# A change to a kernel

A Trainium2 kernel in raw Bass. Each change is traced through the code before it is run; then its result is given, and at the end why.

## The inputs

From the reference program:

~~~python
D_MODEL = 2048
BATCH = 1
SEQ = 256
DEPTH = 1
DEC_BATCH = 1
DEC_SEQ = 64
PAST_LEN = 512
CHUNK = 64
Q_BLOCK = 128
EPS = 1e-6
NEG_INF = -1e30
D_FF = 5632
DA_HEADS = 8
DA_HALF = 64
DA_HEAD_DIM = 2 * DA_HALF
DA_WIDTH = DA_HEADS * DA_HEAD_DIM
MLA_HEADS = 8
Q_LORA = 512
KV_LORA = 256
QK_NOPE = 128
QK_ROPE = 64
QK_HEAD = QK_NOPE + QK_ROPE
V_HEAD = 128
MLA_WIDTH = MLA_HEADS * V_HEAD
MIX_WIDTH = DA_WIDTH + MLA_WIDTH
IN_COLS = 3 * DA_WIDTH + Q_LORA + KV_LORA + QK_ROPE
ROPE_THETA = 10000.0
kernel_name = "hymba_diffattn_mla_macaron_stream"
_drawn_inputs = setup_inputs
def setup_inputs(seed: int = 0) -> dict:
    key = jax.random.key(seed)
    ks = jax.random.split(key, 32)
    f32 = jnp.float32
    L = DEPTH
    def nrm(k, shape, scale=1.0):
        return jax.random.normal(k, shape, f32) * scale
    def gain(k, n):
        return 1.0 + 0.05 * nrm(k, (L, n))
    return {
        "x_prompt": nrm(ks[0], (BATCH, SEQ, D_MODEL)),
        "x_sample": nrm(ks[1], (DEC_BATCH, DEC_SEQ, D_MODEL)),
        "cache_da_k": nrm(ks[2], (L, DEC_BATCH, PAST_LEN, DA_HEADS, DA_HEAD_DIM)),
        "cache_da_v": nrm(ks[3], (L, DEC_BATCH, PAST_LEN, DA_HEADS, DA_HEAD_DIM)),
        "cache_mla_ckv": nrm(ks[4], (L, DEC_BATCH, PAST_LEN, KV_LORA)),
        "cache_mla_krope": nrm(ks[5], (L, DEC_BATCH, PAST_LEN, QK_ROPE)),
        "ffn1_norm": gain(ks[6], D_MODEL),
        "ffn1_w_gate": nrm(ks[7], (L, D_MODEL, D_FF), D_MODEL ** -0.5),
        "ffn1_w_up": nrm(ks[8], (L, D_MODEL, D_FF), D_MODEL ** -0.5),
        "ffn1_w_down": nrm(ks[9], (L, D_FF, D_MODEL), D_FF ** -0.5),
        "mix_norm": gain(ks[10], D_MODEL),
        "w_in": nrm(ks[11], (L, D_MODEL, IN_COLS), D_MODEL ** -0.5),
        "da_lambda_q1": nrm(ks[12], (L, DA_HALF), 0.1),
        "da_lambda_k1": nrm(ks[13], (L, DA_HALF), 0.1),
        "da_lambda_q2": nrm(ks[14], (L, DA_HALF), 0.1),
        "da_lambda_k2": nrm(ks[15], (L, DA_HALF), 0.1),
        "da_subln": gain(ks[16], DA_HEAD_DIM),
        "mla_q_norm": gain(ks[17], Q_LORA),
        "mla_w_uq": nrm(ks[18], (L, Q_LORA, MLA_HEADS * QK_HEAD), Q_LORA ** -0.5),
        "mla_kv_norm": gain(ks[19], KV_LORA),
        "mla_w_ukv": nrm(ks[20], (L, KV_LORA, MLA_HEADS * (QK_NOPE + V_HEAD)), KV_LORA ** -0.5),
        "w_out": nrm(ks[21], (L, MIX_WIDTH, D_MODEL), MIX_WIDTH ** -0.5),
        "ffn2_norm": gain(ks[22], D_MODEL),
        "ffn2_w_gate": nrm(ks[23], (L, D_MODEL, D_FF), D_MODEL ** -0.5),
        "ffn2_w_up": nrm(ks[24], (L, D_MODEL, D_FF), D_MODEL ** -0.5),
        "ffn2_w_down": nrm(ks[25], (L, D_FF, D_MODEL), D_FF ** -0.5),
        "final_norm": 1.0 + 0.05 * nrm(ks[26], (D_MODEL,)),
    }
def setup_inputs(seed=0):
    import zlib
    import numpy as np
    out = dict(_drawn_inputs(seed))
    spreads = {}
    factors = {'cache_mla_krope': 2.711, 'da_lambda_q2': 8.0, 'mla_q_norm': 8.0, 'ffn2_norm': 3.25}
    for name, (base, spread) in spreads.items():
        noise = np.random.default_rng([zlib.crc32(name.encode()), seed]).standard_normal(out[name].shape)
        drawn = base * np.exp(spread * noise) if base else spread * noise
        out[name] = jnp.asarray(drawn.astype(out[name].dtype))
    for name, factor in factors.items():
        out[name] = (out[name] * factor).astype(out[name].dtype)
    return out
~~~

## The kernel

This version passes the check below. Parts that the changes do not touch are left out, as marked.

~~~python
from contextlib import ExitStack
import numpy as np
import concourse.bass as bass
from concourse import mybir
F32 = mybir.dt.float32
F32R = mybir.dt.float32r
ALU = mybir.AluOpType
ACT = mybir.ActivationFunctionType
AX_X = mybir.AxisListType.X
P = 128
D = 2048
KT = D // P
SEQ = 256
DEC = 64
T = SEQ + DEC
PAST = 512
CHUNK = 64
KEYS = PAST + DEC
F = 5632
UC = 512
# ... lines 21 to 26 left out
KVL = 256
ROPE = 64
QKH = DH + ROPE
# ... lines 30 to 36 stand in the diff
BIG = 1e30
SLOPES = [2.0 ** (-8.0 * (i + 1) / HEADS) for i in range(HEADS)]
HB = 4
RAW_SLOTS = 4
SPLIT_SLOTS = 2
TOK = [(0, P), (P, P), (SEQ, DEC)]
NTOK = T + PAST
Y_JOBS = [(j, t, r0, rows) for j in range(4) for t, (r0, rows) in enumerate(TOK)]
C_ID, C_STACK, C_SWAP = 0, 128, 192
C_COS, C_SIN, C_DIST, C_DISTS, C_ALL = 320, 640, 960, 1344, 1920
G_F1, G_MIX, G_F2, G_FIN, G_SUB, G_Q, G_KV, G_ALL = 0, 16, 32, 48, 64, 65, 69, 71
FFN_UNITS, FFN_GROUPS = 12 * PARTS, 6 * PARTS
# ... lines 49 to 57 left out
GR_Z = FFN_GROUPS
GR_OA = GR_Z + 8
# ... lines 60 to 68 left out
Z_TILE = [3, 0, 1, 2]
W_ALL = 15488
X_TOK, S_ROWS, S_LROWS = 0, 11904, 12032
# ... lines 72 to 78 stand in the diff
M_SQ2, M_CCT, M_CCKV, M_CKR, M_RT = 7168, 8704, 9728, 12608, 13120
M_WUKT, M_OLAT = M_P, M_AT + 768
M_CNEW, M_CTNEW = 8192, 8320
# ... lines 82 to 89 left out
def build(nc, x_prompt, x_sample, cache_k, cache_v, cache_ckv, cache_kr,
# ... lines 91 to 93 left out
          y_prompt, y_sample, k_prompt, v_prompt, ckv_prompt, kr_prompt,
          k_sample, v_sample, ckv_sample, kr_sample):
    ctx = ExitStack()
    with ctx:
        def sb(name, shape, dt):
            return ctx.enter_context(nc.sbuf_tensor(name, shape, dt))
        def sem(name):
            return ctx.enter_context(nc.semaphore(name))
# ... lines 102 to 109 left out
        work = sb("work", [P, W_ALL], F32)
# ... lines 111 to 119 left out
        ps = ctx.enter_context(nc.psum_tensor("ps", [P, 8, 512], F32))
        ident = tab[:, C_ID:C_ID + P]
# ... lines 122 to 132 left out
        ck_in = sem("ck_in")
# ... lines 134 to 141 left out
        drained = sem("drained")
# ... lines 143 to 153 left out
        mov_lo_done = sem("mov_lo_done")
# ... lines 155 to 163 left out
        up_tile = sem("up_tile")
        h_tile = sem("h_tile")
        h_hi_done = sem("h_hi_done")
# ... lines 167 to 172 stand in the diff
        biased = sem("biased")
        max_ready = sem("max_ready")
        exp_done = sem("exp_done")
        rows_ready = sem("rows_ready")
        prompt_ready = sem("prompt_ready")
        at_ready = sem("at_ready")
# ... lines 179 to 204 left out
        k_stored = sem("k_stored")
        v_stored = sem("v_stored")
# ... lines 207 to 226 left out
        def wk(at, n, rows=slice(0, P)):
            return work[rows, at:at + n]
        def wk3(at, a, b, rows=slice(0, P)):
            return work[rows, at:at + a * b].rearrange("p (a b) -> p a b", a=a)
        def p_at(h):
            return D_P3 if h % HB == HB - 1 else D_P + DPW * (h % 2)
        def x_part(q, t):
            r0, rows = TOK[t]
            cols = slice(UC * q, UC * q + UC)
            return x_prompt[0, r0:r0 + rows, cols] if t < 2 else x_sample[0, :, cols]
        def x_tokens(q, t):
            return wk(X_TOK + t * D + UC * q, UC, slice(0, TOK[t][1]))
        def x_bank(j):
            return 4 + j % 4
        def y_rows(n):
            j, t, r0, rows = Y_JOBS[n]
            return (y_prompt[0, r0:r0 + rows, UC * j:UC * j + UC] if t < 2
                    else y_sample[0, :, UC * j:UC * j + UC])
        def y_tokens(n):
            j, t, r0, rows = Y_JOBS[n]
            return wk(Y_TOK + t * D + UC * j, UC, slice(0, rows))
# ... lines 248 to 254 left out
        def half_free(g):
            return g - 1
        def scores_half(hf):
# ... lines 258 to 265 stand in the diff
                return n - JOB_CTOK
            hb, j = (n - JOB_KV) // JOB_HB, (n - JOB_KV) % JOB_HB
            return (4, 5, 6, 7, 3)[j] if j < J_K[2] else turned_half(HEADS + 2 * hb) + (0, 1, 2, 0)[j - J_K[2]]
# ... lines 269 to 287 left out
        def score_seg(at, width, b=0):
            if at >= 768:
                return ps[:, b + 2:b + 4, :].rearrange("p a b -> p (a b)")[:, at - 768:at - 768 + width]
# ... lines 291 to 296 stand in the diff
            def load(n, i, src, width=UC):
                if n >= RAW_SLOTS:
                    sp.wait_ge(lo_done, n - RAW_SLOTS + 1 + 12 * i)
                if n - RAW_SLOTS in U_UKV:
                    sp.wait_ge(job_ready, JOB_KV + JOB_HB * U_UKV.index(n - RAW_SLOTS) + J_UKT[1] + 1)
                dst = raw[:, n % RAW_SLOTS, :].rearrange("p (k c) -> p k c", k=UK)[:, :, 0:width]
                sp.dma_start(dst, src).then_inc(raw_in[n % RAW_SLOTS], 16)
            sp.dma_start(tab[:, 0:C_STACK], table[:, 0:C_STACK]).then_inc(id_in, 16)
            def x_load(q):
                for t in range(3):
                    sp.dma_start(x_tokens(q, t), x_part(q, t)).then_inc(x_in[q] if q else x_first[t], 16)
            def ffn_loads(u0, gate, up, down):
                if u0 == 0:
                    x_load(0)
                    for k in range(UK):
                        sp.dma_start(raw[:, 0, UC * k:UC * k + UC], gate[0, P * k:P * k + P, 0:UC]
# ... lines 313 to 321 left out
                if u0 == 0:
                    sp.dma_start(tab[:, C_STACK:C_ALL], table[:, C_STACK:C_ALL]).then_inc(tab_in, 16)
                with sp.Fori(0, PARTS - 1) as i:
# ... lines 325 to 333 left out
            def z_loads(z):
                for q in range(4):
                    n = U_Z + 4 * z + q
                    if z in (3, 6):
                        sp.wait_ge(lo_done, n - RAW_SLOTS + 1)
                        c = Z_COLS[z] + P * Z_TILE[q]
                        sp.dma_start(raw[:, n % RAW_SLOTS, :].rearrange("p (k c) -> p k c", k=KT),
                                     w_in[0, :, c:c + P].rearrange("(k p) c -> p k c", p=P)
# ... lines 342 to 349 stand in the diff
                n = U_UKV[hb]
                sp.wait_ge(lo_done, n - RAW_SLOTS + 1)
                sp.dma_start(raw[:, n % RAW_SLOTS, :].rearrange("p (k c) -> p k c", k=2),
# ... lines 353 to 358 left out
            for j in range(3):
                n = U_UQ + j
                sp.wait_ge(lo_done, n - RAW_SLOTS + 1)
                for k in range(UK):
# ... lines 363 to 366 left out
                    else:
                        dst = dst.rearrange("p (h c) -> p h c", c=DH)
                        src = uq[:, k, HB * (j - 1):HB * j, 0:DH]
                    sp.dma_start(dst, src).then_inc(raw_in[n % RAW_SLOTS], 16)
            for q in range(2):
                out_load(U_OA2 + q, q, 2)
            sp.wait_ge(n_out, 4)
            for k in range(2):
                sp.dma_start(wk3(M_WUV + HEADS * DH * k, HEADS, DH),
# ... lines 376 to 383 left out
            ffn_loads(U_F2, ffn2_gate, ffn2_up, ffn2_down)
            for n in range(Y_FIRST):
# ... lines 386 to 392 stand in the diff
        def _(pool):
            pool.memset(ones[:, :], 1.0).then_inc(ones_set, 1)
            pool.wait_ge(raw_in[0], 16)
            for c, v in enumerate((lq1, lq2, lk1, lk2)):
                pool.dma_start(wk(S_LROWS, HALF, slice(c, c + 1)), v).then_inc(lam_in, 16)
            for col, g, n in ((G_MIX, mix_norm[0], KT), (G_F2, ffn2_norm[0], KT), (G_FIN, final_norm, KT),
                              (G_SUB, da_subln[0], 1), (G_Q, q_norm[0], 4), (G_KV, kv_norm[0], 2)):
                pool.dma_start(wk(S_ROWS, P, slice(col, col + n)),
# ... lines 401 to 408 left out
            def scale_gate(f, i):
                pool.wait_ge(silu_done, PARTS * f + 1 + i)
                pool.tensor_tensor(wk3(F_GS, 4, T), wk3(F_GS, 4, T), R4, ALU.mult).then_inc(gate_scaled, 1)
            def store_tokens(at, width, col, dst_prompt, dst_sample, stored):
                for t, (r0, rows) in enumerate(TOK):
# ... lines 414 to 424 stand in the diff
                    cols = slice(UC * hf, UC * hf + UC)
                    if hf == 0:
# ... lines 427 to 439 stand in the diff
                             cache_ckv[0, 0].rearrange("(k p) c -> p k c", p=P)).then_inc(cc_in, 16)
                kr_src = cache_kr[0, 0].rearrange("(k p) c -> p k c", p=P)
                for half in range(2):
                    pool.dma_start(wk3(M_CKR, 4, P)[:, :, ROPE * half:ROPE * half + ROPE],
# ... lines 444 to 453 left out
        def _(act):
            def hi(n, i=0, cols=None):
# ... lines 456 to 458 left out
                if cols is None:
                    act.copy(w_hi[:, n % SPLIT_SLOTS, :], raw[:, n % RAW_SLOTS, :]).then_inc(hi_done, 1)
                else:
                    for c, (to, at, w) in enumerate(cols):
# ... lines 463 to 483 left out
            def ffn(f, u0, g0):
                def silu(i):
                    act.wait_ge(drained, (g0 + 3 + 6 * (i - 1)) if not isinstance(i, int) else (g0 + 1))
                    act.activation(wk(F_GS, 4 * T), wk(F_GS, 4 * T), ACT.Silu).then_inc(silu_done, 1)
                def split_h(g, i):
                    act.wait_ge(drained, g + 1 + 6 * i)
# ... lines 490 to 540 left out
                for k in range(4):
                    if k < 3:
                        act.wait_ge(h_tile, 3 * (PARTS * (f + 1) - 1) + k + 1)
                    else:
                        act.wait_ge(drained, g0 + FFN_GROUPS - 4)
                    act.copy(h_hi[:, T * k:T * k + T], wk(F_H + T * k, T)).then_inc(h_hi_done, 1)
                def last_steps(q):
                    act.wait_ge(drained, g0 + FFN_GROUPS - 4 + q + 1)
# ... lines 549 to 585 left out
            def out_steps(q):
                act.wait_ge(drained, GR_OB + 4 + q + 1)
# ... lines 588 to 597 left out
            def first_part_hi(n, k):
# ... lines 599 to 602 left out
                cols = slice(UC * k, UC * k + UC)
                act.copy(w_hi[:, n % SPLIT_SLOTS, cols], raw[:, n, cols]).then_inc(first_hi if k < UK - 1 else hi_done, 1)
# ... lines 605 to 631 left out
            def z_steps(z):
                for j in range(4):
# ... lines 634 to 637 left out
                    if z in (3, 6) and j == 2:
                        norm_root(z // 3, D_CKT, D_CV, 4 * T)
# ... lines 640 to 646 left out
            def drain_job(n, dst, src):
                act.wait_ge(job_ready, n + 1)
                act.copy(dst, src).then_inc(job_drained, 1)
            def exps(c, src, p, scale):
                act.wait_ge(max_ready, c + 1)
                st = stat[:, c % 2, :]
                for k, (a, w) in enumerate(SEGS):
# ... lines 654 to 657 left out
                act.wait_ge(n_mean, k)
                act.activation(wk(y, n), wk(v, n), ACT.Sqrt).then_inc(n_root, 1)
            def da_exps(h):
# ... lines 661 to 674 stand in the diff
                        d = slice(HALF * half, HALF * half + HALF)
                        last = act.copy(wk3(D_QD, 4, P, d)[:, :, DEC * half:DEC * half + DEC],
                                        wk3(D_QT, 4, T, d)[:, :, SEQ:T])
                    last.then_inc(qd_set, 1)
                if j == 3:
                    da_exps(HB * hf)
            for hf in range(2):
                for z in range(3 * hf, 3 * hf + 3):
# ... lines 683 to 690 stand in the diff
                    b = 4 * hf
                    act.copy(wk(D_AT, 384), ps[:, b, 0:384])
                    act.copy(wk(D_AT + 384, 512), ps[:, b + 1, :])
                    act.copy(wk(D_AT + 896, P), ps[:, b, 384:512]).then_inc(at_copied, 1)
                h0 = HB * hf
# ... lines 696 to 703 left out
                act.wait_ge(o_copied, h0 + HB)
                act.activation(wk(D_KT, 4 * T), wk(D_QT, 4 * T), ACT.Square).then_inc(n_sq, 1)
# ... lines 706 to 710 left out
            def latent_steps(j):
                if j == 1:
                    o_hi(0, D_O0)
                if j == 2:
                    act.wait_ge(drained, GR_Z + 7)
                    act.activation(wk(M_SQ, 4 * T), wk(M_CQ, 4 * T), ACT.Square).then_inc(n_sq, 1)
                    o_hi(1, D_O1)
                if j == 3:
                    drain_job(JOB_CC, wk(M_KR + T, PAST), ps[:, job_bank(JOB_CC), :])
# ... lines 720 to 723 left out
            act.wait_ge(drained, GR_Z + 8)
# ... lines 725 to 727 left out
            for a in range(2):
                drain_job(JOB_CC + 1 + a, wk(M_CCT + PAST * a, PAST), ps[:, job_bank(JOB_CC + 1 + a), :])
# ... lines 730 to 734 left out
            for t, (r0, rows) in enumerate(TOK):
                n = JOB_CTOK + t
                drain_job(n, wk(ctok_at(t), T, slice(0, rows)), ps[0:rows, job_bank(n), 0:T])
            act.wait_ge(job_drained, JOB_CTOK + 3)
            for t, (r0, rows) in enumerate(TOK):
# ... lines 740 to 742 left out
                act.dma_start(dc, wk(at, KVL, slice(0, rows))).then_inc(ctok_stored, 16)
                act.dma_start(dk, wk(at + KVL, ROPE, slice(0, rows))).then_inc(ctok_stored, 16)
# ... lines 745 to 748 left out
            act.copy(latents(h_hi)[:, :, 0:SEQ], wk3(M_CKV, 2, T)[:, :, 0:SEQ]).then_inc(n_hi, 1)
            act.copy(wk3(M_CNEW, 2, DEC), wk3(M_CKV, 2, T)[:, :, SEQ:T]).then_inc(n_hi, 1)
            next_hi(U_OA2 + 1)
            def mla_exps(c):
                act.wait_ge(at_ready, c)
                exps(c, lambda a, w: score_seg(a, w, pair_half((c - HEADS) // 2)), M_P, MLA_SCALE)
            def mla_copy(c):
                act.wait_ge(at_ready, c + 1)
# ... lines 757 to 768 left out
            for hb in range(2):
                jk, c0 = JOB_KV + JOB_HB * hb, HEADS + 2 * hb
                def drain_k(hh):
                    n = jk + J_K[hh]
                    drain_job(n, wk(M_KN + SEQ * hh, SEQ), ps[:, job_bank(n), 0:SEQ])
                def drain_v(t):
                    n = jk + J_V[t]
                    drain_job(n, wk(M_VM + UC * t, UC), ps[:, job_bank(n), :])
                for a in range(2):
                    drain_job(jk + J_UKT[a], wk(M_WUKT + UC * a, UC), ps[:, job_bank(jk + J_UKT[a]), :])
# ... lines 779 to 784 left out
                drain_job(jk + J_QABS, wk(M_QABS, UC), ps[:, job_bank(jk + J_QABS), :])
# ... lines 786 to 820 left out
        def _(dve):
# ... lines 822 to 840 left out
            def moving_lo(e, q, col):
# ... lines 842 to 845 left out
                last.then_inc(mov_lo_done, 1)
# ... lines 847 to 863 left out
            def ffn(f, u0, g0):
                def drain_gate(s, i, g):
                    dve.wait_ge(unit_used, s + 1 + 12 * i)
                    dve.tensor_tensor(wk3(F_GS, 4, T), bank4(g), R4, ALU.mult).then_inc(drained, 1)
                def drain_up_tile(i, k):
# ... lines 869 to 874 left out
                    dve.tensor_tensor(wk(F_H + T * k, T), bank4(g0 + 1)[:, k, :], wk(F_GS + T * k, T),
                                      ALU.mult).then_inc(h_tile if k < 3 else drained, 1)
# ... lines 877 to 880 left out
                def drain_down(s, i, g, q):
                    dve.wait_ge(unit_used, s + 1 + 12 * i)
                    dve.scalar_tensor_tensor(xT[:, 4 * q:4 * q + 4, :], bank4(g), 0.5, xT[:, 4 * q:4 * q + 4, :],
                                             ALU.mult, ALU.add).then_inc(drained, 1)
# ... lines 885 to 998 left out
            dve.memset(wk(X_TOK + 2 * D, D, slice(DEC, P)), 0.0).then_inc(x_padded, 1)
# ... lines 1000 to 1007 left out
            def first_part_lo(n, k):
                dve.wait_ge(first_hi if k < UK - 1 else hi_done, 3 * n + k + 1 if k < UK - 1 else n + 1)
                cols = slice(UC * k, UC * k + UC)
                dve.tensor_tensor(w_lo[:, n % SPLIT_SLOTS, cols], raw[:, n, cols],
                                  w_hi[:, n % SPLIT_SLOTS, cols].bitcast(F32), ALU.subtract).then_inc(first_lo if k < UK - 1 else lo_done, 1)
            def x_norm():
# ... lines 1014 to 1023 left out
                for t, (r0, rows) in enumerate(TOK):
                    last = dve.tensor_scalar(wk(F_ACC + P * t, P, slice(0, rows)), ones[0:rows, :],
# ... lines 1026 to 1044 left out
            def z_drain(z, dst, tiles=4):
                dve.wait_ge(unit_used, U_Z + 4 * z + 4)
                to, src, r = wk3(dst, tiles, T), bank4(GR_Z + z)[:, 0:tiles, :], over(rstd[:, :], tiles)
                if z in (0, 3):
                    dve.scalar_tensor_tensor(to, src, DA_SCALE, r, ALU.mult, ALU.mult).then_inc(drained, 1)
                else:
                    dve.tensor_tensor(to, src, r, ALU.mult).then_inc(drained, 1)
            def z_steps(z, before=None):
                for j in range(4):
# ... lines 1054 to 1057 left out
                    if z == 0 and j == 2:
                        norm_mean(1, 4 * ((GR_Z + 1) % 2))
# ... lines 1060 to 1062 left out
                        da_norm(z // 3 - 1, j)
                    if z in (4, 7):
                        da_norm(z // 3 - 1, 4 + j)
# ... lines 1066 to 1075 stand in the diff
                link(dve.reciprocal(st[:, 15:20], st[:, 10:15]))
                return st
            def maxes(c, prompt, sample, scale):
# ... lines 1079 to 1082 left out
                dve.tensor_scalar(st[:, 5:10], st[:, 0:5], -scale, None, ALU.mult).then_inc(max_ready, 1)
            def bias_and_max(h):
                if h == 0:
# ... lines 1086 to 1092 stand in the diff
                    dve.memset(wk(p + PW, P - DEC), 0.0)
                dve.scalar_tensor_tensor(wk3(p, 2, PH), over(tab[:, C_DIST:C_DIST + PH], 2), -SLOPES[h],
                                         ps[:, b:b + 2, 0:PH], ALU.mult, ALU.add)
                dve.scalar_tensor_tensor(wk(p + 768, PAST), tab[:, C_DISTS:C_DISTS + PAST], -SLOPES[h],
                                         ps[:, b + 2, :], ALU.mult, ALU.add)
                dve.scalar_tensor_tensor(wk(p + 768 + PAST, DEC), tab[:, C_DISTS + PAST:C_DISTS + KEYS], -SLOPES[h],
                                         ps[:, b, PH:PH + DEC], ALU.mult, ALU.add).then_inc(biased, 1)
                dve.wait_ge(biased, h + 1)
                st = stat[:, h % 2, :]
                pairs = wk3(p, 2, PH)
# ... lines 1103 to 1105 left out
            def da_norm(hf, j):
                if j == 1:
                    dve.wait_ge(n_sum, hf + 1)
                    dve.tensor_scalar(wk3(D_CKT, 4, T), ps[:, 4 * hf:4 * hf + 4, 0:T], 1.0 / DH, EPS, ALU.mult,
# ... lines 1110 to 1114 left out
                if j == 4:
                    newton(D_CKT, D_CV, D_KT, 4 * T)
                if j == 5:
                    y, a = wk(D_CV, 4 * T), wk(D_KT, 4 * T)
                    link(dve.scalar_tensor_tensor(y, a, 1.5, y, ALU.add, ALU.mult))
                    dve.scalar_tensor_tensor(wk(D_O1 if hf else D_O0, 4 * T), wk(D_QT, 4 * T),
                                             gains[:, G_SUB:G_SUB + 1], y, ALU.mult, ALU.mult).then_inc(n_out, 1)
            for hf in range(2):
# ... lines 1123 to 1130 left out
                z_drain(3 * hf + 1, D_KT)
# ... lines 1132 to 1138 left out
                z_drain(3 * hf + 2, D_VT)
# ... lines 1140 to 1153 left out
                def copy_o(h):
                    dve.wait_ge(o_ready, h + 1)
                    at, o = D_QT + T * (h % HB), ps[:, 4 * hf + 2 + h % 2, :]
                    dve.tensor_copy(wk(at + SEQ, DEC), o[:, SEQ:SEQ + DEC]).then_inc(o_split, 1)
# ... lines 1158 to 1206 left out
            def drain_out(s, g, c):
                dve.wait_ge(unit_used, s + 1)
                dve.tensor_tensor(xT[:, 4 * c:4 * c + 4, :], bank4(g), xT[:, 4 * c:4 * c + 4, :],
                                  ALU.add).then_inc(drained, 1)
# ... lines 1211 to 1233 left out
            for j in range(3):
                next_lo(U_UQ + j)
                dve.wait_ge(unit_used, U_UQ + j + 1)
                dve.tensor_copy(wk3((M_QR, M_QN, M_QN + 4 * T)[j], 4, T), bank4(GR_UQ + j)).then_inc(drained, 1)
            next_lo(U_OA2)
            dve.wait_ge(o_lo_done, 2)
            dve.memset(wk(M_CTNEW, KVL, slice(DEC, P)), 0.0).then_inc(pad_zero, 1)
            link(dve.memset(wk(M_QRD, 4 * P), 0.0))
            dve.wait_ge(swap_ready, 2)
            dve.tensor_tensor(wk3(M_RT, 4, T), bank4(GR_ROPE), over(sin, 4), ALU.mult).then_inc(drained, 1)
            link(dve.tensor_tensor(wk3(M_QR, 4, T), wk3(M_QR, 4, T), over(cos, 4), ALU.mult))
            dve.wait_ge(drained, GR_ROPE + 1)
# ... lines 1246 to 1251 left out
            dve.memset(wk(M_P + PW, P - DEC), 0.0).then_inc(pad_zero, 1)
# ... lines 1253 to 1257 left out
            def mask_and_max(c):
                dve.wait_ge(scores_ready, c + 1)
# ... lines 1260 to 1265 left out
            def mla_scale(c):
                st = inverse_sums(c)
                dve.wait_ge(at_ready, c)
# ... lines 1269 to 1271 left out
            def drain_fill(k):
                dve.wait_ge(fill_ready, k + 1)
                x = xT[:, 12 + k % 4, :]
                dve.tensor_tensor(x, ps[:, fill_bank(k), 0:T], x, ALU.add).then_inc(
                    fill_drained if k < 7 else drained, 1)
# ... lines 1277 to 1320 left out
        def _(pe):
# ... lines 1322 to 1325 left out
            def unit(n, i, g, gi, moving, first, last, tiles=4, tile_ready=None, frees=False, between=None,
# ... lines 1327 to 1329 left out
                if first and g >= 2:
                    pe.wait_ge(drained, half_free(g) + gi)
# ... lines 1332 to 1354 left out
            def from_x(u, i, g, gi, e=None, tile_done=None):
                for q in range(4):
                    if e is not None:
                        pe.wait_ge(mov_lo_done, 4 * (e - 1) + q + 1)
                        if q == 3:
                            pe.wait_ge(drained, g)
# ... lines 1361 to 1372 left out
            def spread_rstd():
# ... lines 1374 to 1383 left out
                pe.transpose(ps[0:HALF, 6, 0:4], wk(S_LROWS, HALF, slice(0, 4)), tab[0:4, 0:4]).then_inc(gains_turned, 1)
# ... lines 1385 to 1410 left out
            def turn_tile(j, t):
                r0 = TOK[t][0]
# ... lines 1413 to 1418 left out
            pe.transpose(ps[:, 0, 0:KT], wk(S_ROWS, P, slice(0, KT)), tab[0:KT, 0:KT]).then_inc(gains_turned, 1)
# ... lines 1420 to 1441 left out
            def z_unit(z, q):
                g = GR_Z + z
                if z == 0:
                    pe.wait_ge(mov_lo_done, q + 1)
                    if q == 3:
                        pe.wait_ge(drained, g)
                        add_up(1, 4 * ((g + 1) % 2))
                if z == 1 and q == 0:
                    pe.wait_ge(mean_ready, 1)
                if z == 2 and q == 0:
                    pe.wait_ge(lam_exp, 1)
                if z in (4, 7) and q == 0:
                    pe.wait_ge(n_mean, z // 3)
                if z in (3, 6):
                    z_tile(z, q, 0, KT)
                else:
                    unit(U_Z + 4 * z + q, 0, g, 0, mov(q), q == 0, q == 3, 4 if z < 7 else 3,
                         between={4: lambda: latent_sum(3, 0, M_SQ)} if z == 7 and q == 3 else None)
                if z == 1 and q == 0:
                    pe.wait_ge(drained, GR_Z + 1)
                    pe.wait_ge(lam_sq, 1)
                    pe.matmul(ps[:, 0, 0:2], ones[0:HALF, :], lamin[:, 4:6], start=True, stop=True).then_inc(lam_sum, 1)
                if z in (3, 6) and q == 1:
                    pe.wait_ge(n_sq, z // 3)
                    for a in range(4):
                        ins = pe.matmul(ps[:, 4 * (z // 3 - 1) + a, 0:T], ones[:, :], wk(D_KT + T * a, T),
                                        start=True, stop=True)
                    ins.then_inc(n_sum, 1)
                if z == 7 and q == 2:
                    pe.wait_ge(drained, GR_Z + 7)
                    pe.wait_ge(cc_in, 16 * 3)
                    for kt in range(4):
                        ins = pe.transpose(ps[:, job_bank(JOB_CC), P * kt:P * kt + P], wk(M_CKR + P * kt, P), ident)
                    ins.then_inc(job_ready, 1)
            def z_group(z, q0=0):
                for q in range(q0, 4):
                    z_unit(z, q)
            def latent_sum(k, bank, at):
                pe.wait_ge(n_folded, k - 2)
                pe.matmul(ps[:, bank, 0:T], ones[:, :], wk(at, T), start=True, stop=True).then_inc(n_sum, 1)
            for hf in range(2):
# ... lines 1483 to 1503 stand in the diff
                    hh, b = h % HB, scores_half(hf)
                    qd = wk(D_QD + P * hh, P)
                    pe.matmul(ps[:, b + 2, :], qd, wk(D_CKT + PAST * hh, PAST), start=True, stop=True)
                    pe.matmul(ps[:, b, PH:PH + DEC], qd, wk(D_KT + T * hh + SEQ, DEC), start=True, stop=True)
                    for at, rows, keys in ((0, slice(P, SEQ), SEQ), (SEQ, slice(0, P), P)):
                        for half in range(2):
                            d = slice(HALF * half, HALF * half + HALF)
                            q, k = wk(D_QT + T * hh, T, d), wk(D_KT + T * hh, T, d)
                            ins = pe.matmul(ps[:, b + half, at:at + keys], q[:, rows], k[:, 0:keys],
# ... lines 1513 to 1526 stand in the diff
                def da_transpose(h):
                    pe.wait_ge(prompt_ready, h + 1)
                    p = p_at(h)
                    for col, at in ((0, SEQ), (P, 0), (SEQ, P)):
                        pe.transpose(ps[:, 4 * hf, col:col + P], wk(p + at, P), ident)
                    pe.wait_ge(rows_ready, h + 1)
                    for kt in range(4):
                        pe.transpose(ps[:, 4 * hf + 1, P * kt:P * kt + P], wk(p + 768 + P * kt, P), ident)
                    pe.transpose(ps[:, 4 * hf, 384:512], wk(p + 768 + PAST, P), ident).then_inc(at_ready, 1)
# ... lines 1536 to 1542 stand in the diff
                    out = ps[:, 4 * hf + 2 + h % 2, :]
                    hd = P * (h % HB)
                    pe.matmul(out[:, 0:SEQ], wk(D_VTOK + hd, P), wk(D_AT, SEQ), start=True, stop=False)
                    pe.matmul(out[:, P:SEQ], wk(D_VTOK + UC + hd, P), wk(D_AT + SEQ, P), start=False, stop=True)
                    for kt in range(4):
                        pe.matmul(out[:, SEQ:SEQ + P], wk(D_CV + UC * kt + hd, P), wk(D_AT + 384 + P * kt, P),
                                  start=(kt == 0), stop=False)
                    pe.matmul(out[:, SEQ:SEQ + P], wk(D_VTOK + 2 * UC + hd, P), wk(D_AT + 896, P),
                              start=False, stop=True).then_inc(o_ready, 1)
# ... lines 1552 to 1558 stand in the diff
                da_values(h0)
                da_scores(h0 + 3)
                z_tile(3 * hf + 3, 0, 2, 5)
# ... lines 1562 to 1571 left out
                pe.wait_ge(biased, h0 + HB)
# ... lines 1573 to 1578 left out
            pe.wait_ge(job_drained, JOB_CC + 1)
            pe.wait_ge(o_lo_done, 2)
            out_unit(U_OA, GR_OA, 0, last=False)
            pe.wait_ge(drained, GR_Z + 8)
            pe.matmul(ps[:, 6, 0:T], swap, wk(M_KRAW, T), start=True, stop=True).then_inc(swap_ready, 1)
            latent_sum(4, 7, M_SQ2)
            for a in range(2):
                for kt in range(4):
                    ins = pe.transpose(ps[:, job_bank(JOB_CC + 1 + a), P * kt:P * kt + P],
                                       wk(M_CCKV + KVL * kt + P * a, P), ident)
                ins.then_inc(job_ready, 1)
# ... lines 1590 to 1592 left out
            pe.wait_ge(job_drained, JOB_CTOK)
            out_unit(U_OA + 2, GR_OA + 1, 0, last=False)
            pe.wait_ge(drained, GR_OA + 1)
            pe.wait_ge(n_out, 4)
            for t, (r0, rows) in enumerate(TOK):
                b = job_bank(JOB_CTOK + t)
                for a in range(2):
                    pe.transpose(ps[0:rows, b, P * a:P * a + P], wk(M_CKV + T * a + r0, rows), ident)
                pe.matmul(ps[0:rows, b, KVL:KVL + ROPE], wk(M_KR + r0, rows), tab[:, C_ID:C_ID + ROPE],
                          start=True, stop=True).then_inc(job_ready, 1)
            out_unit(U_OA + 3, GR_OA + 1, 1, first=False)
            pe.wait_ge(job_drained, JOB_CTOK + 3)
# ... lines 1605 to 1607 left out
            pe.wait_ge(drained, GR_UQ + 2)
# ... lines 1609 to 1617 left out
            def mla_scores(c):
                hb, pr = (c - HEADS) // 2, c - HEADS
                jk, b = JOB_KV + JOB_HB * hb, pair_half(hb)
                if pr % 2:
                    pe.wait_ge(exp_done, c)
                    pe.wait_ge(job_drained, jk + J_K[3] + 1)
                else:
                    pe.wait_ge(job_drained, jk + J_K[1] + 1)
# ... lines 1626 to 1641 left out
                if pr % 2 == 0:
                    pe.wait_ge(job_drained, jk + J_QABS + 1)
# ... lines 1644 to 1648 left out
                ins.then_inc(scores_ready, 1)
            def mla_transpose(c):
# ... lines 1651 to 1657 left out
                pe.transpose(ps[:, b, 384:512], wk(M_P + 768 + PAST, P), ident).then_inc(at_ready, 1)
# ... lines 1659 to 1684 left out
            for hb in range(2):
# ... lines 1686 to 1688 left out
                if hb == 0:
                    pe.wait_ge(drained, GR_ROPE + 1)
# ... lines 1691 to 1695 left out
                def ukt_job(a):
# ... lines 1697 to 1702 left out
                    ins.then_inc(job_ready, 1)
                def key_job(hh):
# ... lines 1705 to 1714 left out
                    ins.then_inc(job_ready, 1)
                def lowered_queries():
                    j = jk + J_QABS
                    if hb == 0:
                        pe.wait_ge(drained, GR_OA2 + 1)
                    pe.wait_ge(job_drained, jk + J_UKT[1] + 1)
# ... lines 1721 to 1725 left out
                    ins.then_inc(job_ready, 1)
                def value_job(t):
                    j, t0 = jk + J_V[t], P * t
                    if t == 1:
                        pe.wait_ge(job_drained, jk + J_K[2] + 1)
# ... lines 1731 to 1736 left out
                    ins.then_inc(job_ready, 1)
# ... lines 1738 to 1764 left out
                pe.wait_ge(job_drained, jk + JOB_HB)
# ... lines 1766 to 1774 left out
            pe.wait_ge(drained, GR_OA3 + 1)
# ... lines 1776 to 1781 left out
            def y_job(n):
                j, t, r0, rows = Y_JOBS[n]
# ... lines 1784 to 1842 left out
~~~

## The check

Each version is built for the chip and then run in the instruction-level simulator with its race detector on. The run must end, and the outputs must be finite and agree with the reference within bounds. A version can fail by a data race, a semaphore race, a deadlock, NaN or inf, wrong values, a read of memory that it has not written, or a refusal by the build. The simulator fills memory that was never written with NaN and refuses most reads of bytes that still belong to an earlier tile.

## Change 1, to the kernel above

~~~diff
--- before.py
+++ after.py
@@ -30,7 +30,7 @@
 ROPE_THETA = 10000.0
 EPS = 1e-6
 LAM_INIT = 0.2
-JOB_CC, JOB_CTOK, JOB_KV = 20, 23, 26
+JOB_CC, JOB_CTOK, JOB_KV = 6, 9, 12
 DA_SCALE = HALF ** -0.5
 MLA_SCALE = QKH ** -0.5
 NEG = -1e30
@@ -72,7 +72,8 @@
 F_GS, F_H, F_SQ, F_ACC, F_V, F_T = 6144, 7424, 8704, 9984, 11264, 11584
 D_QT, D_KT, D_VTOK, D_CKT, D_CV, D_P, D_AT, D_P3, D_CST, D_O0 = (
     0, 1280, 2560, 4096, 6144, 8192, 11008, 12032, 12160, 14208)
-D_VT, D_KTOK, D_O1, D_QD = D_CST, D_P, D_P, D_CST + 1280
+D_VT, D_KTOK, D_O1, D_QD = D_CST, D_VTOK, D_P, D_CST + 1280
+SQ = 32
 M_QN, M_QR, M_KN, M_WUV, M_VM, M_KR, M_P, M_AT = 0, 2560, 3840, 5120, 7168, 10752, 11584, 12992
 M_CQ, M_CKV, M_KRAW, M_SQ, M_V, M_Y, M_T, M_CTOK = 0, 3840, 4480, 4800, 6080, 6400, 6720, 11584
 M_QABS, M_QRD = 14400, 14976
@@ -167,6 +168,8 @@
         h_lo_done = sem("h_lo_done")
         job_ready = sem("job_ready")
         job_drained = sem("job_drained")
+        ckt_ready = sem("ckt_ready")
+        ktok_ready = sem("ktok_ready")
         qd_zero = sem("qd_zero")
         qd_set = sem("qd_set")
         scores_ready = sem("scores_ready")
@@ -258,8 +261,8 @@
             return 4 * (1 - hf)
         def job_bank(n):
             if n < JOB_CC:
-                hf, m = n // 10, n % 10
-                return scores_half(hf) + m % 4 if m < 7 else 4 * hf + (2, 3, 2)[m - 7]
+                hf, t = n // 3, n % 3
+                return 4 * hf + (2, 3, 2)[t]
             if n < JOB_CTOK:
                 return (1, 4, 5)[n - JOB_CC]
             if n < JOB_KV:
@@ -291,6 +294,11 @@
             return ps[:, b + at // PH, at % PH:at % PH + width]
         def block_of(w, r0, c0, width=UC):
             return w[0, bass.ds(r0, UK * P), bass.ds(c0, width)].rearrange("(k p) c -> p k c", p=P)
+        def squares(at, n, fb, h):
+            part = wk(at, HB * SQ * n, slice(SQ * fb, SQ * fb + SQ))
+            return part.rearrange("p (h b j) -> p h b j", h=HB, j=SQ)[:, h, :, :]
+        def square_rows(dram, hf, fb, h):
+            return dram[0, 0].rearrange("(b i) h d -> i h b d", i=SQ)[:, HB * hf + h, :, SQ * fb:SQ * fb + SQ]
         block = ctx.enter_context(nc.Block())
         @block.sync
         def _(sp):
@@ -342,8 +350,20 @@
                                      ).then_inc(raw_in[n % RAW_SLOTS], 16)
                     else:
                         load(n, 0, block_of(w_in, UC * q, Z_COLS[z], Z_WIDTH[z]), Z_WIDTH[z])
+            def cache_load(hf):
+                for h in range(HB):
+                    for fb in range(4):
+                        sp.dma_start(squares(D_CST, PAST // SQ, fb, h),
+                                     square_rows(cache_k, hf, fb, h)).then_inc(ck_in, 16)
             for z in range(8):
                 z_loads(z)
+                if z == 0:
+                    sp.wait_ge(mov_lo_done, 4)
+                    cache_load(0)
+                if z == 3:
+                    sp.wait_ge(at_ready, HB)
+                    sp.wait_ge(job_drained, 3)
+                    cache_load(1)
             def out_load(n, rows, cols):
                 load(n, 0, block_of(w_out, UC * rows, UC * cols))
             def ukv_load(hb):
@@ -386,7 +406,7 @@
                 sp.wait_ge(y_odd if n % 2 else y_even, n // 2 + 1)
                 sp.dma_start(y_rows(n), y_tokens(n)).then_inc(y_stored, 16)
             sp.wait_ge(y_stored, 16 * 12)
-            sp.wait_ge(k_stored, 16 * 6)
+            sp.wait_ge(k_stored, 16 * 48)
             sp.wait_ge(v_stored, 16 * 6)
             sp.wait_ge(ctok_stored, 16 * 6)
         @block.gpsimd
@@ -414,11 +434,8 @@
                     dst = (dst_prompt[r0:r0 + rows, col:col + width] if t < 2
                            else dst_sample[:, col:col + width])
                     pool.dma_start(dst, wk(at[t], width, slice(0, rows))).then_inc(stored, 16)
-            kp = k_prompt[0, 0].rearrange("s h d -> s (h d)")
-            ks = k_sample[0, 0].rearrange("s h d -> s (h d)")
             vp = v_prompt[0, 0].rearrange("s h d -> s (h d)")
             vs = v_sample[0, 0].rearrange("s h d -> s (h d)")
-            ck = cache_k[0, 0].rearrange("s h d -> s (h d)").rearrange("(k p) c -> p k c", p=P)
             cv = cache_v[0, 0].rearrange("s h d -> s (h d)").rearrange("(k p) c -> p k c", p=P)
             def mix_traffic():
                 for hf in range(2):
@@ -427,13 +444,17 @@
                         pool.wait_ge(mov_lo_done, 4)
                     else:
                         pool.wait_ge(n_out, 1)
-                    pool.dma_start(wk3(D_CST, 4, UC), ck[:, :, cols]).then_inc(ck_in, 16)
                     pool.dma_start(wk3(D_CV, 4, UC), cv[:, :, cols]).then_inc(cv_in, 16)
-                    pool.wait_ge(job_drained, 10 * hf + 3)
-                    store_tokens([D_KTOK + UC * t for t in range(3)], UC, UC * hf, kp, ks, k_stored)
-                    pool.wait_ge(job_drained, 10 * hf + 7)
-                    pool.memset(wk(D_QD, UC), 0.0).then_inc(qd_zero, 1)
-                    pool.wait_ge(job_drained, 10 * hf + 10)
+                    pool.wait_ge(ktok_ready, hf + 1)
+                    for fb in range(4):
+                        for h in range(HB):
+                            pool.dma_start(square_rows(k_prompt, hf, fb, h),
+                                           squares(D_KTOK, T // SQ, fb, h)[:, 0:SEQ // SQ, :]).then_inc(k_stored, 16)
+                        for b in range(DEC // SQ):
+                            part = wk(D_KTOK, HB * T, slice(SQ * fb, SQ * fb + SQ)).rearrange("p (h c) -> p h c", h=HB)
+                            pool.dma_start(k_sample[0, 0, SQ * b:SQ * b + SQ, HB * hf:HB * hf + HB, SQ * fb:SQ * fb + SQ],
+                                           part[:, :, SEQ + SQ * b:SEQ + SQ * b + SQ]).then_inc(k_stored, 16)
+                    pool.wait_ge(job_drained, 3 * hf + 3)
                     store_tokens([D_VTOK + UC * t for t in range(3)], UC, UC * hf, vp, vs, v_stored)
                 pool.wait_ge(o_copied, 8)
                 pool.dma_start(wk3(M_CCKV, 4, KVL),
@@ -661,14 +682,7 @@
                 p = p_at(h)
                 exps(h, lambda a, w: wk(p + a, w), p, 1.0)
             def job_steps(hf, j):
-                if j == 1:
-                    for t, (r0, rows) in enumerate(TOK):
-                        n = 10 * hf + t
-                        drain_job(n, wk(D_KTOK + UC * t, UC, slice(0, rows)), ps[0:rows, job_bank(n), :])
                 if j == 2:
-                    for hh in range(HB):
-                        n = 10 * hf + 3 + hh
-                        drain_job(n, wk(D_CKT + PAST * hh, PAST), ps[:, job_bank(n), :])
                     act.wait_ge(qd_zero, hf + 1)
                     act.wait_ge(drained, GR_Z + 3 * hf + 1)
                     for half in range(2):
@@ -683,8 +697,9 @@
                     z_steps(z)
                 if hf == 1:
                     act.wait_ge(v_stored, 16 * 3)
+                act.wait_ge(k_stored, 16 * 24 * (hf + 1))
                 for t, (r0, rows) in enumerate(TOK):
-                    n = 10 * hf + 7 + t
+                    n = 3 * hf + t
                     drain_job(n, wk(D_VTOK + UC * t, UC), ps[:, job_bank(n), :])
                 def da_copy(h):
                     act.wait_ge(at_ready, h + 1)
@@ -1066,10 +1081,24 @@
                         if j == 1:
                             dve.wait_ge(n_out, z // 3)
                             z_drain(z - 1, before)
+                    if z in (2, 5) and j == 0:
+                        turn_keys(z // 3)
+                    if z in (2, 5) and j == 1:
+                        turn_cache(z // 3)
                     if z in (2, 5) and j == 3:
                         bias_and_max(HB * (z // 3))
                     if z == 7:
                         latent_steps(j)
+            def turn_cache(hf):
+                dve.wait_ge(ck_in, 16 * 16 * (hf + 1))
+                dve.transpose(wk(D_CKT, HB * PAST), wk(D_CST, HB * PAST)).then_inc(ckt_ready, 1)
+                dve.wait_ge(ckt_ready, hf + 1)
+                dve.memset(wk(D_QD, UC), 0.0).then_inc(qd_zero, 1)
+            def turn_keys(hf):
+                dve.wait_ge(drained, GR_Z + 3 * hf + 2)
+                if hf == 1:
+                    dve.wait_ge(v_stored, 16 * 3)
+                dve.transpose(wk(D_KTOK, HB * T), wk(D_KT, HB * T)).then_inc(ktok_ready, 1)
             def inverse_sums(c):
                 dve.wait_ge(exp_done, c + 1)
                 st = stat[:, c % 2, :]
@@ -1086,7 +1115,6 @@
                     dve.wait_ge(tab_in, 16)
                 p, b = p_at(h), scores_half(h // HB)
                 dve.wait_ge(scores_ready, h + 1)
-                dve.wait_ge(k_stored, 16 * 3 * (h // HB + 1))
                 if h >= 2:
                     dve.wait_ge(at_ready, h - 2 if h % HB == HB - 1 else h - 1)
                 if h % HB != 2:
@@ -1483,21 +1511,13 @@
                 z_group(3 * hf, 1 if hf else 0)
                 z_group(3 * hf + 1)
                 def turn_tokens(n0, at):
-                    for t, (r0, rows) in enumerate(TOK):
-                        if n0 % 10 and t == 2:
+                    for t, (r0, _) in enumerate(TOK):
+                        if t == 2:
                             pe.wait_ge(job_drained, n0 + 1)
-                        rows = P if n0 % 10 else rows
                         for hh in range(HB):
-                            ins = pe.transpose(ps[0:rows, job_bank(n0 + t), P * hh:P * hh + P],
-                                               wk(at + T * hh + r0, rows), ident)
+                            ins = pe.transpose(ps[:, job_bank(n0 + t), P * hh:P * hh + P],
+                                               wk(at + T * hh + r0, P), ident)
                         ins.then_inc(job_ready, 1)
-                def turn_cache(hh):
-                    n = 10 * hf + 3 + hh
-                    if hh:
-                        pe.wait_ge(job_drained, n - 3)
-                    for kt in range(4):
-                        ins = pe.transpose(ps[:, job_bank(n), P * kt:P * kt + P], wk(D_CST + UC * kt + P * hh, P), ident)
-                    ins.then_inc(job_ready, 1)
                 def da_scores(h):
                     if h > HB * hf:
                         pe.wait_ge(biased, h)
@@ -1513,14 +1533,10 @@
                                             start=True, stop=True)
                     ins.then_inc(scores_ready, 1)
                 z_unit(3 * hf + 2, 0)
+                z_unit(3 * hf + 2, 1)
+                z_unit(3 * hf + 2, 2)
                 pe.wait_ge(drained, GR_Z + 3 * hf + 2)
-                turn_tokens(10 * hf, D_KT)
-                z_unit(3 * hf + 2, 1)
-                pe.wait_ge(ck_in, 16 * (hf + 1))
-                for hh in range(HB):
-                    turn_cache(hh)
-                z_unit(3 * hf + 2, 2)
-                pe.wait_ge(job_drained, 10 * hf + 7)
+                pe.wait_ge(ckt_ready, hf + 1)
                 pe.wait_ge(qd_set, hf + 1)
                 da_scores(HB * hf)
                 z_unit(3 * hf + 2, 3)
@@ -1536,7 +1552,7 @@
                 def da_values(h):
                     pe.wait_ge(at_copied, h + 1)
                     if h == HB * hf:
-                        pe.wait_ge(job_drained, 10 * hf + 10)
+                        pe.wait_ge(job_drained, 3 * hf + 3)
                         pe.wait_ge(cv_in, 16 * (hf + 1))
                     if h >= 2:
                         pe.wait_ge(o_copied, h - 1)
@@ -1552,7 +1568,7 @@
                 h0 = HB * hf
                 da_scores(h0 + 1)
                 pe.wait_ge(drained, GR_Z + 3 * hf + 3)
-                turn_tokens(10 * hf + 7, D_VT)
+                turn_tokens(3 * hf, D_VT)
                 da_transpose(h0)
                 z_tile(3 * hf + 3, 0, 0, 2)
                 da_scores(h0 + 2)
~~~

### Trace

1. Hunks in order.
- Job constants: `JOB_CC, JOB_CTOK, JOB_KV` go from 20, 23, 26 to 6, 9, 12.
- Layout: `D_KTOK` moves from `D_P` (8192) to `D_VTOK` (2560); `SQ = 32`.
- New semaphores `ckt_ready`, `ktok_ready`.
- `job_bank` keeps three V jobs per half.
- Helpers `squares`, `square_rows`.
- sync: `cache_load(0)` after `z_loads(0)`, `cache_load(1)` after `z_loads(3)`; final `k_stored` is 16*48.
- gpsimd: cache K load, old K stores and the `D_QD` memset go; 24 square stores per half are added.
- ACT: K and cache drains go; a `k_stored` wait stands before the V drains.
- DVE: `turn_keys`, `turn_cache` added; `k_stored` wait dropped from `bias_and_max`.
- PE: K and cache transposes go; `ckt_ready` gates the scores.

2. Are the job numbers consistent? The old half had 3 + 4 + 3 jobs; the new one has 3. Half 0 uses n = 0, 1, 2 and half 1 uses 3, 4, 5, so `JOB_CC` = 6; the gaps of 3 to `JOB_CTOK` and `JOB_KV` are kept. `turn_tokens(3 * hf, D_VT)` increments `job_ready` three times, and `drain_job` waits n + 1. Banks are `4 * hf + (2, 3, 2)[t]`; t = 2 reuses t = 0's bank and waits `job_drained, n0 + 1`, which is 1 and then 4. `da_values` waits 3 and 6. Consistent.

3. Does the 32x32 turn give the right K cache? `squares(D_CST, 16, fb, h)` spans partitions 32fb to 32fb+31 and 4*32*16 = 2048 columns; the head slice is [32, 16, 32]. `square_rows` gives [i, b, d], also [32, 16, 32]. So partition 32fb+i, column 512h+32b+j holds K[32b+i, h, 32fb+j]. The Trainium skill's Vector page says the DVE transposes 32x32 blocks independently. After it, partition 32fb+j, column 512h+32b+i holds that value: partition is the dimension, column the token. `wk(D_CKT + PAST * hh, PAST)` reads exactly this layout. Last block fb = 3, b = 15 ends at partition 127, token 511.

4. And the new K stores? `D_KT` is [128 dims, 4*320]. After the turn, partition 32fb+i, column 320h+32b+j holds token 32b+i, dimension 32fb+j. Prompt: blocks 0 to 7, [32, 8, 32] on both sides. Sample: columns 256 and 288 of each head, [32, 4, 32] on both sides, tokens 0-31 and 32-63. Per fb there are 4 + 2 DMAs, so 24 per half and 48 in all; waits 16*24*(hf+1) and 16*48 agree. Innermost runs are 32 contiguous floats and SBUF partitions sit in dim 0, so the DMA forms are legal. The transposes are fp32, SBUF to SBUF, 1280 and 2048 columns by 128 partitions, all multiples of 32; the Trainium skill does not give a dtype limit for this op.

5. `D_KTOK` now occupies 2560 to 3840, inside `D_VTOK` (2560 to 4096). Can V overwrite K before it is stored? ACT runs `act.wait_ge(k_stored, 16 * 24 * (hf + 1))` before the V drains. Can `turn_keys(1)` overwrite V of half 0? The stores are covered by `v_stored, 16 * 3`. The PE reads in `da_values(0..3)` end in `o_ready` 4, which DVE's `copy_o(3)` waited on earlier in its own stream. In half 0 that area was x tokens, long since turned. ACT's V writes precede `v_stored` through `job_drained` 3.

6. `turn_keys` reads `D_KT` after `dve.wait_ge(drained, GR_Z + 3 * hf + 2)`, the count after z = 1 or z = 4 is drained; `z_drain(3 * hf + 1, D_KT)` stands before those steps. Same-engine read after write is therefore on a semaphore. `turn_cache` waits `ck_in` 256, then 512: 16 DMAs of 16 each. The second batch cannot satisfy the first wait, since it follows `at_ready` 4, itself downstream of `ckt_ready` 1 through `da_scores`.

7. `D_CST` is 12160 to 14208; `D_VT` is its first 1280 columns, `D_QD` 13440 to 13952, and `D_P3` ends at 12032+1408 = 13440, as `DPW` is (11008-8192)/2. Load 0 uses `mov_lo_done` 4, the gate of the removed pool load of the same region. Load 1 waits `at_ready` 4 and `job_drained` 3. The former follows score reads of `D_QD` and head 3's reads of `D_P3`; the latter follows V's turn out of `D_VT`. Does load 1, now earlier than `n_out` 1, meet the normalisation scratch? Printed `da_norm` lines use `D_CKT`, `D_CV`, `D_KT`, `D_QT` and `D_O0` at 14208, none inside.

8. `D_QD` lies in the transposed source. `turn_cache` waits its own `ckt_ready` before the memset, then `qd_zero` releases ACT's fill, then `qd_set` releases PE. The V turn at t = 2, hh = 3 reads 128 columns from 1216, so 64 columns of `D_QD`; those are written and ordered through `qd_set`.

9. `D_CKT` in half 1 was normalisation scratch. `da_norm(0, ...)` ends within z = 4, before `turn_cache(1)` at z = 5, j = 1, and ACT's root read precedes the Newton step. PE reads after `ckt_ready`. The removed `k_stored` wait guarded `D_P`, which no longer holds K. `D_P` reuse by head 4 still waits `at_ready` 3, head 2's transposition.

10. Score banks: half 0 uses 4-6, half 1 uses 0-2. PE keeps `drained, GR_Z + 3 * hf + 2` before the first score, which covers the z = 1 or z = 4 group there. The z = 2 group is in the other half. ACT's bank 0 and 1 copies of half 0 are ordered by `at_copied`, waited in `da_values(3)`. The removed cache jobs no longer occupy these banks.

11. A cycle? sync waits `mov_lo_done` 4 before z = 1 loads; the four z = 0 units are issued already. It waits `at_ready` 4 before z = 4 loads; PE reaches `da_transpose(3)` needing only unit (3, 0) of z = 3. DVE's `turn_cache` at z = 2, j = 1 waits for `ck_in`, issued at z = 0. ACT at j = 2 needs `qd_zero` from that step; PE needs units 0-2 and `qd_set`; DVE at j = 3 needs scores, issued before unit 3. Pool's K stores need only `ktok_ready`; `turn_keys(1)` needs V stores pool issued in half 0. No cycle shows; exact split order in left-out `z_steps` lines is unseen.

12. No fault follows from the printed lines. The riskiest new access is the early `cache_load(1)` over `D_P3`, `D_VT` and `D_QD`; `sp.wait_ge(at_ready, HB)` with `sp.wait_ge(job_drained, 3)` closes it. The sharing of `D_VTOK` is closed by the `k_stored` and `v_stored` waits. Remaining doubt lies in builder rules for the fp32 DVE transpose and in unseen step order. The forecast is a pass.

Verdict before the run: it passes the check (chance of passing: 77 in 100).

### Result

The version passed the check. It also gave the right result on a Trainium2 chip.

## Why change 1 passed

A near version failed with a data race:

~~~text
RaceCondition: Single-core race (core 0)
WRITE(work) without proper synchronization with prior op WRITE(work) that updates ck_in to 272, but this WRITE only waited on ck_in >= 256. The prior op is SDMA packets on HWDGE queue of SP (qSPDynamicHW) engines 0,1,2,3,4,5,6,7,8,9,10,11,12,13,14,15 (#181 on engine 0).
Prior Instruction I-231 :  SP DMACopy wait:S[job_drained]>=3 out=[dt.float32@work_set+12160:[[15488, 32], [32, 16], [1, 32]]] in=[dt.float32@in_cache_da_k_set+512:[[1024, 32], [32768, 16], [1, 32]]] queue=qSPDynamicHW mode=Copy oob_is_err=True cce_op=AluOpType.bypass single_packet=False ant_dge_precooked=True  update:S[ck_in]+=16
[cut]
~~~

From that version to this one:

~~~diff
--- before.py
+++ after.py
@@ -362,5 +362,5 @@
                     cache_load(0)
                 if z == 3:
-                    sp.wait_ge(scores_ready, HB)
+                    sp.wait_ge(at_ready, HB)
                     sp.wait_ge(job_drained, 3)
                     cache_load(1)
~~~

The weakest place is the reload of `D_CST` (12160 to 14208). `cache_load(1)` overwrites most of head 3's score buffer, from column 12160 on: `p_at(3)` is `D_P3`, 12032 to 13440.

`bias_and_max(3)` writes that buffer after `scores_ready` reaches 4, the `exps` follow, and `da_transpose(3)` then reads it. Its last transpose raises `at_ready` to 4 after `prompt_ready` and `rows_ready`. So `sp.wait_ge(at_ready, HB)` puts the load after those uses, and `sp.wait_ge(job_drained, 3)` covers the V turn out of `D_VT`.

The near version waited on `scores_ready`, the same signal that releases the DVE's bias writes, so DMA and DVE could write together. The message's prior write is the first DMA of the second batch: column 12160, source offset 512 (head 4), taking `ck_in` to 272. The later write had waited only for 256, as the DVE had in `turn_cache(0)`; likely it is a bias write of head 3, but the message does not name it. The removed Pool load of this region waited `n_out` 1 in half 1.

The deciding rule comes from code and message: a load into a shared buffer whose last use is compute on other engines must wait for a signal that follows that last use.

The trace in hindsight. The forecast was right. Step 7 decided it: `at_ready` 4 "follows score reads of `D_QD` and head 3's reads of `D_P3`".

Step 11 is false in "Pool's K stores need only `ktok_ready`": on the same queue, half 1's stores also stand behind `pool.wait_ge(n_out, 1)` and half 0's V stores. No cycle follows, since `da_norm(0, 5)`, which gives `n_out` 1, precedes `turn_keys(1)`.

Step 5's place for `copy_o(3)` and step 11's order of units rest partly on left-out lines. The simulator pass settles the doubts over the builder's acceptance of the fp32 DVE transpose and over step order there; the chip run gave the right result too.

To carry over. When a DMA load is moved earlier into a buffer that aliases another tile, check that its wait follows that tile's last write and last read, and is not the signal that merely releases the writer.
